# A change to a kernel

A Trainium2 kernel in Tile for eight cores. Each change is traced through the code before it is run; then its result is given, and at the end why.

## The inputs

From the reference program:

~~~python
D_MODEL = 1024
BATCH = 1
SEQ = 512
DEPTH = 2
MEM_LEN = 256
GRID_W = 64
Q_BLOCK = 128
EPS = 1e-6
ATTN_HEADS = 8
ATTN_KV_HEADS = 2
HEAD_DIM = 64
ATTN_Q_W = ATTN_HEADS * HEAD_DIM
ATTN_KV_W = ATTN_KV_HEADS * HEAD_DIM
ROPE_THETA = 10000.0
GMLP_W = 512
GMLP_GROUPS = 4
GMLP_GROUP_W = GMLP_W // GMLP_GROUPS
GMLP_CHUNK = 128
LRU_W = 512
LRU_HEADS = 8
LRU_HEAD_W = LRU_W // LRU_HEADS
CONV_W = 4
LRU_C = 8.0
N_DIR = 2
N_BRANCH = 3
XATTN_HEADS = 4
XATTN_HEAD_DIM = D_MODEL // XATTN_HEADS
D_FF = 2816
MIX_IN_W = ATTN_Q_W + 2 * ATTN_KV_W + 2 * GMLP_W + 2 * LRU_W + N_BRANCH * D_MODEL
MIX_IN_SPLITS = (
    ATTN_Q_W,
    ATTN_Q_W + ATTN_KV_W,
    ATTN_Q_W + 2 * ATTN_KV_W,
    ATTN_Q_W + 2 * ATTN_KV_W + GMLP_W,
    ATTN_Q_W + 2 * ATTN_KV_W + 2 * GMLP_W,
    ATTN_Q_W + 2 * ATTN_KV_W + 2 * GMLP_W + LRU_W,
    ATTN_Q_W + 2 * ATTN_KV_W + 2 * GMLP_W + 2 * LRU_W,
)
kernel_name = "hybrid_gated_parallel_encoder"
_first_inputs = setup_float32
~~~

The reference program's inputs, by name, type and shape, before any split over the cores:

~~~text
x: bfloat16 [1, 512, 1024]
mem: bfloat16 [1, 256, 1024]
ffn1_norm: bfloat16 [2, 1024]
ffn1_w_in: bfloat16 [2, 1024, 5632]
ffn1_w_out: bfloat16 [2, 2816, 1024]
mix_norm: bfloat16 [2, 1024]
w_mix_in: bfloat16 [2, 1024, 5888]
b_gate: bfloat16 [2, 3072]
q_norm: bfloat16 [2, 64]
k_norm: bfloat16 [2, 64]
attn_up: bfloat16 [2, 512, 1024]
gmlp_v_norm: bfloat16 [2, 512]
gmlp_ws: bfloat16 [2, 4, 128, 128]
gmlp_bs: bfloat16 [2, 4, 128]
gmlp_up: bfloat16 [2, 512, 1024]
lru_conv_w: bfloat16 [2, 4, 512]
lru_conv_b: bfloat16 [2, 512]
lru_wa: bfloat16 [2, 2, 8, 64, 64]
lru_ba: bfloat16 [2, 2, 512]
lru_wi: bfloat16 [2, 2, 8, 64, 64]
lru_bi: bfloat16 [2, 2, 512]
lru_lambda: bfloat16 [2, 2, 512]
lru_up: bfloat16 [2, 512, 1024]
w_mix_out: bfloat16 [2, 1024, 1024]
xattn_norm: bfloat16 [2, 1024]
mem_norm: bfloat16 [2, 1024]
xattn_wq: bfloat16 [2, 1024, 1024]
xattn_wkv: bfloat16 [2, 1024, 2048]
xattn_wo: bfloat16 [2, 1024, 1024]
ffn2_norm: bfloat16 [2, 1024]
ffn2_w_in: bfloat16 [2, 1024, 5632]
ffn2_w_out: bfloat16 [2, 2816, 1024]
final_norm: bfloat16 [1024]
~~~

## The kernel

This version passes the check below. Parts that the changes do not touch are left out, as marked.

~~~python
import numpy as np
from concourse import bass, mybir
BF = mybir.dt.bfloat16
F16 = mybir.dt.float16
F32 = mybir.dt.float32
U16 = mybir.dt.uint16
ACT = mybir.ActivationFunctionType
ALU = mybir.AluOpType
AX = mybir.AxisListType
CORES = ("core_a", "core_b", "hbm")
QUADS = ("core_a", "core_b")
L = 2
T = 512
HT = 256
NH = 2
D = 1024
KD = 8
FH = 352
FM = (128, 128, 96)
MEM = 256
EPS = 1e-6
GC1 = 0.7978845608028654
GC2 = 0.7978845608028654 * 0.044715
# ... lines 24 to 61 left out
class _Kernel:
    def __init__(self, tc, ins, out):
        self.tc, self.nc, self.ins, self.out = tc, tc.nc, ins, out
        self.wq = []
        self.todo = []
# ... lines 67 to 69 left out
    def pooled(self, ins):
        if self.pool_last is not None:
            self.tc.add_manual_dep(
                ins.ins,
                self.pool_last.ins.name,
                mybir.DependencyInfo(mybir.DependencyClass.NoSync, mybir.DependencyReason.DATA),
                reason="pool order",
            )
        self.pool_last = ins
        return ins
# ... lines 80 to 100 left out
    def wload(self, out, in_):
# ... lines 102 to 109 left out
        if self.gate is not None:
# ... lines 111 to 117 left out
        self.wq.append(ins)
        for _ in range(2 if len(self.wq) > 4 else 0):
# ... lines 120 to 123 left out
    def setup(self):
        nc, ins, cp = self.nc, self.ins, self.cp
        self.xin = cp.tile([128, 4, 128], BF, name="xin")
        nc.sync.dma_start(out=self.xin[:], in_=ins["x"][0].rearrange("(t p) f -> p t f", p=128))
# ... lines 128 to 134 stand in the diff
        self.ident = cp.tile([128, 128], BF, name="ident")
        nc.vector.memset(idf[:], 1.0)
        nc.gpsimd.affine_select(
# ... lines 138 to 140 left out
        nc.vector.tensor_copy(self.ident[:], idf[:])
        self.ident16 = cp.tile([128, 128], F16, name="ident16")
        nc.vector.tensor_copy(self.ident16[:], idf[:])
        self.ones = cp.tile([128, 1], BF, name="ones")
# ... lines 145 to 147 left out
        ps = self.pt.tile([128, 2], BF, name="ps_rows0", tag="sm")
        nc.tensor.transpose(ps[:], rows0[:], self.ident[0:2, 0:2])
# ... lines 150 to 157 left out
    def pcol(self, key, i=0):
        if key == "ffn1_norm":
            return self.par0[:, i : i + 1]
        c = self.prow[key] + i
        return self.par[:, c : c + 1]
    def param_loads(self):
        nc, ins, cp = self.nc, self.ins, self.cp
# ... lines 165 to 171 left out
        def put(key, cnt, src, cols=slice(0, 128)):
# ... lines 173 to 176 left out
            later(rows[r[key] : r[key] + cnt, cols], src)
        for k in ("mix_norm", "xattn_norm", "ffn2_norm"):
            put(k, 2, ins[k][:, :])
        put("final_norm", 1, ins["final_norm"][:].unsqueeze(0))
# ... lines 181 to 185 left out
        put("mem_norm", 16, ins["mem_norm"][:, :].rearrange("l (k p) -> (l k) p", p=128))
        cw = ins["lru_conv_w"][:, :, :].rearrange("l k c -> (l k) c")
        put("conv_w", 8, cw, lo)
        put("conv_w", 8, cw, hi)
        put("conv_b", 2, ins["lru_conv_b"][:, :], lo)
        put("conv_b", 2, ins["lru_conv_b"][:, :], hi)
        for key, nm in (("ba", "lru_ba"), ("bi", "lru_bi"), ("lam", "lru_lambda")):
            put(key, 2, ins[nm][:, :, :].rearrange("l d c -> l (d c)"))
        put("gvn", 2, ins["gmlp_v_norm"][:, :], lo)
# ... lines 195 to 201 stand in the diff
            later(
                out=self.qg[:, i].rearrange("p l f -> p (l f)"),
                in_=ins[k][:, :].rearrange("l f -> (l f)").partition_broadcast(128),
            )
        self.wst = cp.tile([128, L, 2, 64], BF, name="wst")
        for i, k in enumerate(("lru_wa", "lru_wi")):
            later(out=self.wst[:, :, i], in_=ins[k][:, :, 0].rearrange("l d i o -> (d i) l o"))
        self.wsr = cp.tile([128, L, 128], BF, name="wsr")
        later(out=self.wsr[:], in_=ins["gmlp_ws"][:, 0].rearrange("l p q -> p l q"))
        self.bsr = cp.tile([64, L, 128], BF, name="bsr")
# ... lines 212 to 215 left out
        self.bsb = [self.bsr[:, l] for l in range(L)]
    def param_cols(self):
        nc, cp = self.nc, self.cp
        ps = self.pt.tile([128, 64], BF, name="ps_rows", tag="sm")
        nc.tensor.transpose(ps[:], self.rows[:], self.ident[0:64, 0:64])
        self.par = cp.tile([128, 64], F32, name="par")
        nc.vector.tensor_copy(self.par[:], ps[:])
# ... lines 223 to 248 stand in the diff
        lam = par[:, c : c + 2]
        ab = cp.tile([128, 2], F32, name="lam_abs")
# ... lines 251 to 286 stand in the diff
        nc.gpsimd.memset(self.kT[:], 0.0)
        self.vaug = cp.tile([128, 4, 72], F16, name="vaug")
        nc.gpsimd.memset(self.vaug[:], 0.5)
        self.vn = cp.tile([128, 4, 128], F16, name="vn")
# ... lines 291 to 312 stand in the diff
                for t in range(2):
                    nc.tensor.transpose(pm[:, j, t], memn[:, t, 128 * (k + j) : 128 * (k + j) + 128], self.ident16[:])
            nc.scalar.copy(self.memT[:, k : k + 2], pm[:].rearrange("p j t f -> p j (t f)"))
    def plan(self, us, fn):
        self.todo.append((us, fn))
    def pump(self, us):
        gate = self.cc.last_trigger if self.nsem else None
        while us > 0 and self.todo:
            t, fn = self.todo.pop(0)
            us -= t
            self.gate, gate = gate, None
            fn()
    def load_ffn(self, l, which):
        ins, wp = self.ins, self.wp
        wi = ins[f"ffn{which}_w_in"]
        wo = ins[f"ffn{which}_w_out"]
        src = wi[l].rearrange("(k p) n -> p k n", p=128)
        w = []
        def part(k, j):
            if not w:
                w.append(wp.tile([128, KD, 2, FH], BF, name="win", tag="win", bufs=2))
                w.append(wp.tile([128, 3, D], BF, name="wout", tag="wout", bufs=2))
# ... lines 335 to 341 left out
    def load_mix(self, l):
        ins, wp = self.ins, self.wp
        src = ins["w_mix_in"][l].rearrange("(k p) n -> p k n", p=128)
        w = {}
        def head():
            p = self.psp
            wf = w["f"] = wp.tile([128, KD, 256], BF, name="wfeat", tag="wfeat")
            wt = w["t"] = wp.tile([128, KD, 256], BF, name="wtok", tag="wtok")
# ... lines 350 to 370 left out
        for b, nm in ((1, "gmlp_up"), (0, "attn_up"), (2, "lru_up")):
# ... lines 372 to 374 left out
    def load_kv(self, l):
        w = []
        def part(j):
            src = self.ins["xattn_wkv"][l].rearrange("(k p) n -> p k n", p=128)
            if not w:
                w.append(self.wp.tile([128, KD, 2, 256], BF, name="wkv", tag="wkv"))
# ... lines 381 to 396 left out
    def send(self, dst, src, **pattern):
# ... lines 398 to 400 left out
        inc = cc.remote_dma_broadcast_einops(dst, src, remote_sem=sem, **pattern)
        self.pooled(cc.last_trigger)
        cc.wait_inc(sem, inc or 16, acquire=[dst])
    def sx_a(self, h, gkey, gi, final=False):
# ... lines 405 to 410 left out
        if final:
            xg = self.wk.tile([128, HT], F16, name="xg", tag="xg")
            nc.vector.tensor_scalar(out=xg[:], in0=xr[:], scalar1=g, scalar2=None, op0=ALU.mult)
            pf = self.pt.tile([128, 2, 128], F16, name="ps_f", tag="sm")
# ... lines 415 to 419 left out
        self.xs[h] = sq, pay
# ... lines 421 to 428 left out
    def pre_a(self, h):
# ... lines 430 to 434 left out
        rs = self.wk.tile([128, 2], F32, name="rs", tag="rs", bufs=4)
        self.pow(rs[:], tot[:])
        self.rs[h] = rs
    def pre_b(self, h):
# ... lines 439 to 447 left out
        rb = self.wk.tile([128, HT], F32, name="rb", tag="rb", bufs=3)
        nc.scalar.copy(rb[:], pr[:])
        self.rb[h] = rb
    def xk(self, h, k, sl=slice(0, HT)):
        return self.xall[h][:, k, sl]
    def ffn_mm(self, h, i, w):
        nc, m = self.nc, FM[i]
        win = w[0]
        if i == 0:
            self.hid[h] = self.wk.tile([128, 3, HT], F16, name="hid", tag="hid")
# ... lines 458 to 463 left out
        self.pf[h, i] = p
    def ffn_ev(self, h, i):
        nc, wk, m = self.nc, self.wk, FM[i]
        p, rb, hid = self.pf.pop((h, i)), self.rb[h], self.hid[h]
        v = wk.tile([128, 2, HT], F16, name="ffn_v", tag="ffn_v")
        nc.vector.tensor_tensor(v[0:m], p[0:m], rb[0:m].unsqueeze(1).to_broadcast([m, 2, HT]), op=ALU.mult)
        th = wk.tile([128, HT], F32, name="ffn_th", tag="ffn_th")
# ... lines 471 to 474 left out
    def ffn_out(self, h, s, w):
        nc = self.nc
        wout = w[1]
        if s == 0:
            self.part[h] = self.wk.tile([128, 8, HT], F16, name="part", tag="part")
        part, hid = self.part[h], self.hid[h]
        p = self.pm.tile([128, 2, HT], F32, name="ps_out", tag="mm")
        for j in range(2):
            for i, m in enumerate(FM):
                nc.tensor.matmul(
                    p[:, j], lhsT=wout[0:m, i, 128 * (s + j) : 128 * (s + j) + 128], rhs=hid[0:m, i],
                    start=(i == 0), stop=(i == 2),
                )
        nc.scalar.copy(part[:, s : s + 2], p[:])
        if s == 6:
            self.send(self.a2a[h][:], part[:], rearrange="R p S f -> S p R f")
    def ffn_red(self, h):
        nc = self.nc
        p = self.pt.tile([128, HT], F32, name="ps_red", tag="sm")
# ... lines 494 to 504 stand in the diff
            tail[0]()
        self.ffn_mm(0, 2, w)
        if tail:
            tail[1]()
        self.ffn_ev(0, 2)
        if not tail:
            self.pre_a(1)
# ... lines 512 to 522 stand in the diff
            self.pre_b(1)
# ... lines 524 to 529 stand in the diff
        self.sx_a(0, *gain)
        self.ffn_out(1, 0, w)
        self.ffn_out(1, 2, w)
        self.sx_b(0)
        self.pump(2)
# ... lines 535 to 540 stand in the diff
        def t1():
# ... lines 542 to 557 stand in the diff
        for k in range(KD):
            nc.tensor.matmul(pl[:], lhsT=wf[:, k, 128:256], rhs=self.xk(h, k), start=(k == 0), stop=(k == KD - 1))
        self.pl[h] = pl
    def mix_lxev(self, h):
        nc, pl, rb = self.nc, self.pl[h], self.rb[h]
        nc.vector.tensor_tensor(self.lxp[0:64, 2 + HT * h : 2 + HT * h + HT], pl[0:64], rb[0:64], op=ALU.mult)
        o = 2 + T - HT * (h + 1)
        nc.vector.tensor_tensor(self.lxp[64:128, o : o + HT][:, ::-1], pl[64:128], rb[64:128], op=ALU.mult)
    def mix_tok(self, h, t, w):
        nc, wt = self.nc, w["t"]
        if t == 0:
            self.ptok[h] = self.pm.tile([128, 2, 256], F32, name="ps_tok", tag="mm")
        for k in range(KD):
            nc.tensor.matmul(
                self.ptok[h][:, t], lhsT=self.xk(h, k, slice(128 * t, 128 * t + 128)), rhs=wt[:, k],
                start=(k == 0), stop=(k == KD - 1),
            )
    def mix_gu(self, h, w):
        nc, wf = self.nc, w["f"]
        pg = self.pm.tile([128, HT], F32, name="ps_gu", tag="mm")
        for k in range(KD):
            nc.tensor.matmul(pg[:], lhsT=wf[:, k, 0:128], rhs=self.xk(h, k), start=(k == 0), stop=(k == KD - 1))
        self.pg[h] = pg
    def mix_tokev(self, h):
        nc = self.nc
        tk = self.tk[h] = self.wk.tile([128, 2, 256], F32, name="tok", tag="tok")
        for t in range(2):
            nc.scalar.activation(tk[:, t], self.ptok[h][:, t], ACT.Copy, scale=self.rs[h][:, t : t + 1])
    def qk_a(self, l, h):
        nc, wk, tk = self.nc, self.wk, self.tk[h]
        tt = slice(2 * h, 2 * h + 2)
        qk_in = tk[:, :, 0:128].rearrange("p t (c f) -> p t c f", c=2)
        sq = wk.tile([128, 2, 2, 64], F32, name="qk_sq", tag="qk_sq", bufs=1)
        nc.scalar.activation(sq[:], qk_in, ACT.Square)
        t1 = self.t1[h] = wk.tile([128, 2, 2, 64], F32, name="qk_t1", tag="qk_t1")
        nc.vector.tensor_tensor(t1[:], qk_in, self.GC[l][:, tt], op=ALU.mult)
        rq0 = wk.tile([128, 4], F32, name="qk_rs", tag="qk_rs")
        nc.vector.reduce_sum(rq0[:], sq[:].rearrange("p t c f -> p (t c) f"), axis=AX.X)
        nc.vector.tensor_scalar(out=rq0[:], in0=rq0[:], scalar1=1.0 / 64, scalar2=EPS, op0=ALU.mult, op1=ALU.add)
        rq = self.rq[h] = wk.tile([128, 2, 2], F32, name="qk_rq", tag="qk_rq")
        self.pow(rq[:].rearrange("p t c -> p (t c)"), rq0[:])
        nc.scalar.copy(self.vaug[:, tt, 0:64], tk[:, :, 128:192])
        b = wk.tile([128, 2, 2, 64], F32, name="qk_b", tag="qk_b")
        for s in range(2):
            ia = tk[:, :, 0:128].rearrange("p t (e s f) -> p t e s f", s=2, f=16)[:, :, :, 1 - s]
            ga = self.GS[l][:, tt].rearrange("p t c (g s f) -> p t (c g) s f", g=2, s=2)[:, :, :, s]
            oa = b[:].rearrange("p t c (g s f) -> p t (c g) s f", g=2, s=2)[:, :, :, s]
            nc.vector.tensor_tensor(oa, ia, ga, op=ALU.mult)
        nc.vector.tensor_tensor(t1[:], t1[:], b[:], op=ALU.add)
    def qk_b(self, h):
        nc = self.nc
        qk = self.wk.tile([128, 2, 128], F16, name="qk_o", tag="qk_o")
        nc.vector.tensor_tensor(
            qk[:].rearrange("p t (c f) -> p t c f", c=2), self.t1[h][:],
            self.rq[h][:].unsqueeze(3).to_broadcast([128, 2, 2, 64]), op=ALU.mult,
        )
        pq = self.pt.tile([128, 2, 128], F16, name="ps_qT", tag="sm")
        for t in range(2):
            nc.tensor.transpose(pq[:, t], qk[:, t], self.ident16[:])
        hs = slice(HT * h, HT * h + HT)
# ... lines 618 to 624 stand in the diff
        self.gelu_b(g2[:], self.tk[h][:, :, 192:256], self.gva[h])
        gsq = wk.tile([128, 2, 64], F32, name="gv_sq", tag="gv_sq")
        nc.vector.tensor_tensor(gsq[:], g2[:], g2[:], op=ALU.mult)
        gss = wk.tile([128, 2], F32, name="gv_ss", tag="gv_ss")
        nc.vector.reduce_sum(gss[:], gsq[:], axis=AX.X)
        self.send(self.gall[h][:], gss[:], repeat="R p f -> S p R f")
        self.g2v[h] = g2
    def gu_s(self, h):
# ... lines 633 to 642 stand in the diff
        nc.vector.reduce_sum(tot[:], self.gall[h][:].rearrange("p r t -> p t r"), axis=AX.X)
        nc.vector.tensor_scalar(out=tot[:], in0=tot[:], scalar1=1.0 / 2048, scalar2=EPS, op0=ALU.mult, op1=ALU.add)
        rv = wk.tile([128, 2], F32, name="grv", tag="grv")
        self.pow(rv[:], tot[:])
        self.grv[h] = rv
    def gmlp_b(self, l, h):
        nc, wk = self.nc, self.wk
        rv = self.grv[h]
        ps = self.pt.tile([128, 2, 128], F32, name="ps_sv", tag="sm")
        for t in range(2):
            tt = 2 * h + t
            nc.vector.tensor_scalar(
                out=self.vn[:, tt, 0:64], in0=self.g2v[h][:, t], scalar1=rv[:, t : t + 1], scalar2=0.5, op0=ALU.mult, op1=ALU.mult
            )
            nc.tensor.matmul(ps[:, t], lhsT=self.vn[:, tt], rhs=self.wsT[l][:], start=True, stop=True)
        sv = wk.tile([64, 2, 128], F16, name="gsv", tag="gsv")
        c = self.prow["gvn"] + l
        nc.vector.scalar_tensor_tensor(
            sv[:], in0=ps[0:64], scalar=self.par[0:64, c : c + 1], in1=self.bsb[l][:].unsqueeze(1).to_broadcast([64, 2, 128]),
            op0=ALU.mult, op1=ALU.add,
        )
        pay = wk.tile([64, HT], F16, name="gpay", tag="gpay")
        nc.vector.tensor_tensor(pay[:], sv[:].rearrange("p t f -> p (t f)"), self.g2u[h][0:64], op=ALU.mult)
        self.send(self.br[1][h][:], pay[:], repeat="R (p j) f -> S (R p) j f", sizes={"p": 16, "j": 4})
    def at_s(self, qb):
        nc = self.nc
        qs = self.qT[:, 128 * qb : 128 * qb + 128]
        p1 = self.pm.tile([128, T], F32, name="ps_s1", tag="mm")
        nc.tensor.matmul(p1[:], lhsT=qs, rhs=self.kT[:], start=True, stop=True)
        nm = self.nm[qb] = self.wk.tile([128, 1], BF, name="nm", tag="nm", bufs=4)
        nc.vector.reduce_max(nm[:], p1[:], axis=AX.X, negate=True)
    def at_p(self, qb):
        nc = self.nc
        qs = self.qT[:, 128 * qb : 128 * qb + 128]
        p2 = self.pm.tile([128, 4, 128], F32, name="ps_s2", tag="mm")
        for kb in range(4):
            nc.tensor.matmul(p2[:, kb], lhsT=self.kT[:, 128 * kb : 128 * kb + 128], rhs=qs, start=True, stop=False)
            nc.tensor.matmul(p2[:, kb], lhsT=self.nm[qb][:].to_broadcast([128, 128]), rhs=self.ident[:], start=False, stop=True)
        self.p2[qb] = p2
    def at_e(self, qb):
        pT = self.pT[qb] = self.wk.tile([128, 4, 128], F16, name="pT", tag="pT")
        self.nc.scalar.activation(pT[:], self.p2[qb][:], ACT.Exp)
    def at_o(self, qb):
        nc, wk = self.nc, self.wk
        h, t = qb // 2, qb % 2
        po = self.pt.tile([128, 72], F32, name="ps_o", tag="sm")
        for kb in range(4):
            nc.tensor.matmul(po[:], lhsT=self.pT[qb][:, kb], rhs=self.vaug[:, kb], start=(kb == 0), stop=(kb == 3))
        rc = wk.tile([128, 1], F32, name="att_rc", tag="att_rc")
        nc.vector.reciprocal(rc[:], po[:, 64:65])
        on = self.on[qb] = wk.tile([128, 64], F16, name="att_o", tag="att_o")
        nc.vector.tensor_scalar(out=on[:], in0=po[:, 0:64], scalar1=rc[:], scalar2=None, op0=ALU.mult)
    def at_t(self, qb):
        h, t = qb // 2, qb % 2
        if t == 0:
            self.poT[h] = self.pt.tile([64, 2, 128], F16, name="ps_oT", tag="sm")
        self.nc.tensor.transpose(self.poT[h][:, t], self.on[qb][:], self.ident16[:])
    def at_send(self, h):
        pay = self.wk.tile([64, HT], F16, name="apay", tag="apay")
        self.nc.vector.tensor_copy(pay[:], self.poT[h][:].rearrange("p t f -> p (t f)"))
        self.send(self.br[0][h][:], pay[:], repeat="R (p j) f -> S (R p) j f", sizes={"p": 16, "j": 4})
    def lru_conv(self, l):
        nc = self.nc
        px = self.pm.tile([128, T], F32, name="ps_cv", tag="mm")
        for j in range(5):
            nc.tensor.matmul(px[:], lhsT=self.dg[l][:, j], rhs=self.lxp[:, j : j + T], start=(j == 0), stop=(j == 4))
        xc = self.xc = self.wk.tile([128, T], F16, name="xc", tag="xcb", bufs=1)
        nc.scalar.activation(xc[:], px[:], ACT.Identity, bias=self.pcol("conv_b", l))
    def lru_gate(self, l, i):
        nc, key = self.nc, ("ba", "bi")[i]
        p = self.pm.tile([128, T], F32, name="ps_ri", tag="mm")
        nc.tensor.matmul(p[:], lhsT=self.wab[l][:, i], rhs=self.xc[:], start=True, stop=True)
        t = self.th[i] = self.wk.tile([128, T], F32, name=f"th{key}", tag="th" + key, bufs=1)
        cb = self.prow[key] + l
        nc.scalar.activation(t[:], p[:], ACT.Tanh, scale=0.5, bias=self.hpar[:, cb : cb + 1])
    def lru_az(self, l):
        nc, thr = self.nc, self.th[0]
        sp, msp = self.sp4[:, l : l + 1], self.msp4[:, l : l + 1]
# ... lines 721 to 735 stand in the diff
        hh = self.hh = self.wk.tile([128, T], F32, name="lru_h", tag="thba", bufs=1)
        nc.vector.tensor_tensor_scan(out=hh[:], data0=self.la[:], data1=u[:], initial=0.0, op0=ALU.mult, op1=ALU.add)
    def lru_pay(self, h):
        nc, wk, hh = self.nc, self.wk, self.hh
        lo, hi = slice(0, 64), slice(64, 128)
        o = T - HT * (h + 1)
        s = wk.tile([128, HT], F16, name="lru_s", tag="lru_s", bufs=1)
        nc.vector.tensor_tensor(s[hi], hh[lo, HT * h : HT * h + HT], hh[hi, o : o + HT][:, ::-1], op=ALU.add)
        pay = wk.tile([128, HT], F16, name="lpay", tag="lpay")
        nc.vector.tensor_tensor(pay[hi], s[hi], self.g2u[h][hi], op=ALU.mult)
        self.send(self.br[2][h][:], pay[hi], repeat="R (p j) f -> S (R p) j f", sizes={"p": 16, "j": 4})
    def gate_mm(self, h, b, w):
        nc, wg = self.nc, w["g"]
        if b == 0:
            self.gt[h] = self.wk.tile([128, 3, HT], F16, name="gt", tag="gt")
        p = self.pm.tile([128, HT], F32, name="ps_g", tag="mm")
        for k in range(KD):
            nc.tensor.matmul(p[:], lhsT=wg[:, k, b], rhs=self.xk(h, k), start=(k == 0), stop=(k == KD - 1))
        nc.vector.tensor_tensor(self.gt[h][:, b], p[:], self.rb[h][:], op=ALU.mult)
# ... lines 755 to 759 left out
    def up(self, h, b, w):
        nc = self.nc
        if b == 1:
            self.mg[h] = self.wk.tile([128, 3, HT], F16, name="mg", tag="mg")
# ... lines 764 to 766 left out
        nc.vector.scalar_tensor_tensor(self.mg[h][:, b], in0=self.gt[h][:, b], scalar=1.0, in1=p[:], op0=ALU.add, op1=ALU.mult)
    def merge(self, h):
        nc, m = self.nc, self.mg[h]
        nc.vector.tensor_tensor(m[:, 1], m[:, 1], m[:, 2], op=ALU.add)
        pay = self.wk.tile([128, HT], F16, name="mpay", tag="mpay")
        nc.vector.tensor_tensor(pay[:], m[:, 0], m[:, 1], op=ALU.add)
        self.send(self.mall[h][:], pay[:], repeat="R p f -> S p R f")
    def mix_out(self, h, w):
        nc, wm = self.nc, w["o"]
        p = self.pm.tile([128, HT], F32, name="ps_mo", tag="mm")
        for k in range(KD):
            nc.tensor.matmul(p[:], lhsT=wm[:, k], rhs=self.mall[h][:, k], start=(k == 0), stop=(k == KD - 1))
        nc.vector.scalar_tensor_tensor(self.xres[h][:], in0=p[:], scalar=0.25, in1=self.xres[h][:], op0=ALU.mult, op1=ALU.add)
    def mix(self, l, w, tail, w_kv):
        self.pre_a(0)
        self.mix_lx(0, w)
        self.mix_tok(0, 0, w)
        self.pre_b(0)
# ... lines 785 to 805 stand in the diff
        self.pre_b(1)
# ... lines 807 to 861 stand in the diff
            for b in (1, 2, 0):
                self.up(h, b, w)
            self.merge(h)
            self.pump(1)
        for h in range(NH):
            self.mix_out(h, w)
            self.sx_a(h, "xattn_norm", l)
            self.sx_b(h)
            self.pump(2)
# ... lines 871 to 879 stand in the diff
        pk = self.pm.tile([128, 2, MEM], F32, name="ps_xk", tag="mm")
        for m in range(2):
            for k in range(KD):
                nc.tensor.matmul(pk[:, m], lhsT=wkv[:, k, 0, 128 * m : 128 * m + 128], rhs=mg[:, k], start=(k == 0), stop=(k == KD - 1))
        xk = wk.tile([128, 2, MEM], F16, name="xk", tag="xk")
        nc.scalar.copy(xk[:], pk[:])
        pv = self.pm.tile([128, 2, 256], F32, name="ps_xv", tag="mm")
        for m in range(2):
            for k in range(KD):
                nc.tensor.matmul(pv[:, m], lhsT=mg[:, k, 128 * m : 128 * m + 128], rhs=wkv[:, k, 1], start=(k == 0), stop=(k == KD - 1))
# ... lines 890 to 902 stand in the diff
                nc.tensor.matmul(pq[:, m], lhsT=wq[:, k, 128 * m : 128 * m + 128], rhs=hq[:, k], start=(k == 0), stop=(k == KD - 1))
        sc = wk.tile([128, 1], F32, name="xsc", tag="xsc")
        nc.vector.tensor_scalar(out=sc[:], in0=self.rs[h][:, bass.ds(self.vpar, 1)], scalar1=1.0 / 16, scalar2=None, op0=ALU.mult)
        q = wk.tile([128, 2, 128], F16, name="xq", tag="xq")
        nc.scalar.copy(q[:], pq[:])
        self.xst[h] = sc, q
    def xs1(self, h):
        nc, wk = self.nc, self.wk
        sc, q = self.xst[h]
        xk, xv = self.xkv
        ps = self.pm.tile([128, MEM], F32, name="ps_xs", tag="mm")
        for m in range(2):
            nc.tensor.matmul(ps[:], lhsT=q[:, m], rhs=xk[:, m], start=(m == 0), stop=(m == 1))
        nm = wk.tile([128, 2], F32, name="xnm", tag="xnm")
        nc.vector.reduce_max(nm[:, 0:1], ps[:], axis=AX.X, negate=True)
        nc.vector.tensor_tensor(nm[:, 0:1], nm[:, 0:1], sc[:], op=ALU.mult)
        P = self.xP[h] = wk.tile([128, MEM], F16, name="xP", tag="xP")
        sm = wk.tile([128, 1], F32, name="xsm", tag="xsm")
        nc.scalar.activation(P[:], ps[:], ACT.Exp, scale=sc[:], bias=nm[:, 0:1], accum_out=sm[:])
        nc.vector.reciprocal(sm[:], sm[:])
        nc.vector.tensor_scalar(out=P[:], in0=P[:], scalar1=sm[:], scalar2=None, op0=ALU.mult)
    def xo(self, h):
        nc, wk = self.nc, self.wk
        xk, xv = self.xkv
        P = self.xP[h]
        pp = self.pt.tile([128, 2, 128], F16, name="ps_xT", tag="sm")
        for m in range(2):
            nc.tensor.transpose(pp[:, m], P[:, 128 * m : 128 * m + 128], self.ident16[:])
        PT = wk.tile([128, 2, 128], F16, name="xPT", tag="xPT")
        nc.vector.tensor_copy(PT[:], pp[:])
        po = self.pt.tile([128, 2, 128], F32, name="ps_xo", tag="sm")
# ... lines 934 to 937 left out
        nc.scalar.copy(pay[:], po[:])
        self.send(
# ... lines 940 to 946 stand in the diff
        self.pump(1)
        self.xs1(1)
        self.xo(1)
        self.pump(1)
        for h in range(NH):
# ... lines 952 to 954 left out
            self.pump(2)
    def xattn_out(self, h, w):
# ... lines 957 to 959 left out
        for k in range(KD):
            hd, d = k // 2, k % 2
            nc.tensor.matmul(p[:], lhsT=wo[:, k], rhs=self.oall[h][:, 2 * hd : 2 * hd + 2, d], start=(k == 0), stop=(k == KD - 1))
        nc.vector.tensor_tensor(self.xres[h][:], self.xres[h][:], p[:].rearrange("p s f -> p (s f)"), op=ALU.add)
    def finish(self, h):
        nc = self.nc
        self.pre_a(h)
        rs = self.rs[h]
# ... lines 968 to 974 left out
    def run(self):
        tc, nc = self.tc, self.nc
        with (
            tc.sbuf_pool(name="const", bufs=1) as cp,
            tc.sbuf_pool(name="wts", bufs=1) as wp,
            tc.sbuf_pool(name="work", bufs=2) as wk,
            tc.psum_pool(name="pmm", bufs=5) as pm,
            tc.psum_pool(name="psm", bufs=3) as pt,
        ):
            self.cp, self.wp, self.wk, self.pm, self.pt = cp, wp, wk, pm, pt
# ... lines 985 to 989 left out
            self.gall = [cp.tile([128, 8, 2], F32, name=f"gall{h}") for h in two]
            self.br = [[cp.tile([128, 4, HT], F16, name=f"br{b}_{h}") for h in two] for b in range(3)]
# ... lines 992 to 998 stand in the diff
            with tc.collective(replica_groups=[list(range(8))], shared_outs=shared, sems=52) as cc:
                self.cc = cc
                self.body()
    def body(self):
# ... lines 1003 to 1005 left out
        self.setup()
        vp = nc.vector.partition_id()
# ... lines 1008 to 1033 stand in the diff
            if more:
                w_mix = self.load_mix(l + 1)
                w_kv = self.load_kv(l + 1)
            self.xattn(l, w_x)
# ... lines 1038 to 1044 stand in the diff
        tail[0]()
        tail[1]()
        self.finish(1)
# ... lines 1048 to 1050 left out
~~~

## The check

Each version is built for the chip and then run in the instruction-level simulator with its race detector on. The run must end, and the outputs must be finite and agree with the reference within bounds. A version can fail by a data race, a semaphore race, a deadlock, NaN or inf, wrong values, a read of memory that it has not written, or a refusal by the build. The simulator fills memory that was never written with NaN and refuses most reads of bytes that still belong to an earlier tile. Tile gives a tile its slot at its first write; tiles of one tag take their slots in the order in which the code first writes them, while other ready work may be reordered; a deadlock over slots is found when the kernel is built.

## Change 1, to the kernel above

~~~diff
--- before.py
+++ after.py
@@ -128,7 +128,7 @@
         rows0 = cp.tile([2, 128], BF, name="rows0")
         nc.scalar.dma_start(out=rows0[:], in_=ins["ffn1_norm"][:, :])
         self.psp = nc.sync.partition_id()
-        warm = cp.tile([128, 1], F32, name="warm")
+        warm = self.warm = cp.tile([128, 1], F32, name="warm")
         nc.vector.memset(warm[:], 0.0)
         nc.scalar.activation(warm[:], warm[:], ACT.Tanh)
         idf = cp.tile([128, 128], F32, name="idf")
@@ -195,7 +195,7 @@
         assert n <= 64
         self.prow = r
         rope = nc.inline_tensor(_rope_tables(), name="rope_tab")
-        self.rt = self.wk.tile([128, 4, 2, 64], F32, name="rt", tag="lru_a", bufs=1)
+        self.rt = cp.tile([128, 4, 2, 64], F32, name="rt")
         later(self.rt[:], rope[:, :, :].rearrange("(t p) c f -> p t c f", p=128))
         self.qg = cp.tile([128, 2, L, 64], BF, name="qg")
         for i, k in enumerate(("q_norm", "k_norm")):
@@ -223,26 +223,14 @@
         nc.vector.tensor_scalar(out=self.par[:, 0:7], in0=self.par[:, 0:7], scalar1=1.0 / 16, scalar2=None, op0=ALU.mult)
         self.hpar = cp.tile([128, 64], F32, name="hpar")
         nc.vector.tensor_scalar(out=self.hpar[:], in0=self.par[:], scalar1=0.5, scalar2=None, op0=ALU.mult)
-    def param_prep(self):
-        nc, cp = self.nc, self.cp
-        par, rt = self.par, self.rt
+    def param_once(self):
+        nc, cp, par = self.nc, self.cp, self.par
         nc.vector.tensor_scalar(out=self.qg[:, 0], in0=self.qg[:, 0], scalar1=0.125, scalar2=None, op0=ALU.mult)
-        qs = cp.tile([128, 2, L, 64], BF, name="qgs")
+        qs = self.qs = cp.tile([128, 2, L, 64], BF, name="qgs")
         qv = self.qg[:].rearrange("p i l (b s f) -> p (i l b) s f", b=2, s=2)
         sv = qs[:].rearrange("p i l (b s f) -> p (i l b) s f", b=2, s=2)
         for s in range(2):
             nc.vector.tensor_copy(sv[:, :, s], qv[:, :, 1 - s])
-        self.GC, self.GS = [], []
-        for l in range(L):
-            gc = cp.tile([128, 4, 2, 64], F32, name=f"gc{l}")
-            gs = cp.tile([128, 4, 2, 64], F32, name=f"gs{l}")
-            for j, (g, q) in enumerate(((gc, self.qg), (gs, qs))):
-                for i in range(2):
-                    nc.vector.tensor_tensor(
-                        g[:, :, i], rt[:, :, j], q[:, i, l].unsqueeze(1).to_broadcast([128, 4, 64]), op=ALU.mult
-                    )
-            self.GC.append(gc)
-            self.GS.append(gs)
         self.sp4 = cp.tile([128, 2], F32, name="sp4")
         self.msp4 = cp.tile([128, 2], F32, name="msp4")
         c = self.prow["lam"]
@@ -251,36 +239,16 @@
         nc.vector.scalar_tensor_tensor(ab[:], in0=lam, scalar=-1.0, in1=lam, op0=ALU.mult, op1=ALU.max)
         nc.scalar.activation(ab[:], ab[:], ACT.Exp, scale=-1.0)
         nc.scalar.activation(ab[:], ab[:], ACT.Ln, bias=1.0)
-        mx = cp.tile([128, 2], F32, name="lam_mx")
+        nc.scalar.activation(self.warm[:], self.warm[:], ACT.Tanh)
+        mx = self.lmx = cp.tile([128, 2], F32, name="lam_mx")
         nc.vector.tensor_scalar(out=mx[:], in0=lam, scalar1=-1.0, scalar2=0.0, op0=ALU.mult, op1=ALU.max)
-        nc.vector.tensor_tensor(mx[:], mx[:], ab[:], op=ALU.add)
-        nc.vector.tensor_scalar(out=self.sp4[:], in0=mx[:], scalar1=4.0, scalar2=None, op0=ALU.mult)
-        nc.vector.tensor_scalar(out=self.msp4[:], in0=mx[:], scalar1=-4.0, scalar2=None, op0=ALU.mult)
-        pw = cp.tile([128, L, 5], F32, name="convp")
-        nc.vector.memset(pw[:], 0.0)
-        self.dg = []
-        for l in range(L):
-            c = self.prow["conv_w"] + 4 * l
-            nc.vector.tensor_copy(pw[0:64, l, 0:4], par[0:64, c : c + 4])
-            for i in range(4):
-                nc.vector.tensor_copy(pw[64:128, l, 4 - i : 5 - i], par[64:128, c + i : c + i + 1])
-            dg = cp.tile([128, 5, 128], F16, name=f"convd{l}")
-            for j in range(5):
-                nc.vector.tensor_scalar(out=dg[:, j], in0=self.ident16[:], scalar1=pw[:, l, j : j + 1], scalar2=None, op0=ALU.mult)
-            self.dg.append(dg)
+        self.lab = ab
         wb = cp.tile([128, L, 2, 128], BF, name="wab")
         nc.gpsimd.memset(wb[:], 0.0)
         for d in range(2):
             p = slice(64 * d, 64 * d + 64)
             nc.vector.tensor_copy(wb[p, :, :, p], self.wst[p])
         self.wab = [wb[:, l] for l in range(L)]
-        self.wsT = []
-        for l in range(L):
-            pw = self.pt.tile([128, 128], BF, name="ps_ws", tag="sm")
-            nc.tensor.transpose(pw[:], self.wsr[:, l], self.ident[:])
-            wt = cp.tile([128, 128], BF, name=f"wsT{l}")
-            nc.scalar.copy(wt[:], pw[:])
-            self.wsT.append(wt)
         self.qT = cp.tile([128, T], F16, name="qT")
         self.kT = cp.tile([128, T], F16, name="kT")
         nc.gpsimd.memset(self.qT[:], 0.0)
@@ -291,22 +259,55 @@
         nc.gpsimd.memset(self.vn[:], 0.0)
         self.lxp = cp.tile([128, T + 4], F16, name="lxp")
         nc.gpsimd.memset(self.lxp[:], 0.0)
+        self.pw = cp.tile([128, L, 5], F32, name="convp")
+        nc.gpsimd.memset(self.pw[:], 0.0)
+        self.GC, self.GS, self.dg, self.wsT = {}, {}, {}, {}
+    def param_lam(self):
+        nc, mx = self.nc, self.lmx
+        nc.vector.tensor_tensor(mx[:], mx[:], self.lab[:], op=ALU.add)
+        nc.vector.tensor_scalar(out=self.sp4[:], in0=mx[:], scalar1=4.0, scalar2=None, op0=ALU.mult)
+        nc.vector.tensor_scalar(out=self.msp4[:], in0=mx[:], scalar1=-4.0, scalar2=None, op0=ALU.mult)
+    def param_rope(self, l):
+        nc, cp, rt = self.nc, self.cp, self.rt
+        gc = self.GC[l] = cp.tile([128, 4, 2, 64], F32, name=f"gc{l}")
+        gs = self.GS[l] = cp.tile([128, 4, 2, 64], F32, name=f"gs{l}")
+        for j, (g, q) in enumerate(((gc, self.qg), (gs, self.qs))):
+            for i in range(2):
+                nc.vector.tensor_tensor(
+                    g[:, :, i], rt[:, :, j], q[:, i, l].unsqueeze(1).to_broadcast([128, 4, 64]), op=ALU.mult
+                )
+    def param_conv(self, l):
+        nc, cp, par, pw = self.nc, self.cp, self.par, self.pw
+        c = self.prow["conv_w"] + 4 * l
+        nc.vector.tensor_copy(pw[0:64, l, 0:4], par[0:64, c : c + 4])
+        nc.vector.tensor_copy(pw[64:128, l, 1:5][:, ::-1], par[64:128, c : c + 4])
+        dg = self.dg[l] = cp.tile([128, 5, 128], F16, name=f"convd{l}")
+        for j in range(5):
+            nc.vector.tensor_scalar(out=dg[:, j], in0=self.ident16[:], scalar1=pw[:, l, j : j + 1], scalar2=None, op0=ALU.mult)
+        p = self.pt.tile([128, 128], BF, name="ps_ws", tag="sm")
+        nc.tensor.transpose(p[:], self.wsr[:, l], self.ident[:])
+        wt = self.wsT[l] = cp.tile([128, 128], BF, name=f"wsT{l}")
+        nc.scalar.copy(wt[:], p[:])
     def mem_load(self):
         self.mem = self.wk.tile([128, 2, D], BF, name="mem", tag="outt", bufs=1)
         self.wload(self.mem[:], self.ins["mem"][0].rearrange("(t p) f -> p t f", p=128))
-    def mem_prep(self):
+    def mem_sq(self):
         nc, cp, wk, mem = self.nc, self.cp, self.wk, self.mem
-        ss = cp.tile([128, 2], F32, name="mem_ss")
+        ss = self.mem_ss = cp.tile([128, 2], F32, name="mem_ss")
         sc = wk.tile([128, D], BF, name="mem_sq", tag="t4", bufs=1)
         for t in range(2):
             nc.scalar.activation(sc[:], mem[:, t], ACT.Square, accum_out=ss[:, t : t + 1])
+    def mem_norm(self):
+        nc, cp, wk, mem, ss = self.nc, self.cp, self.wk, self.mem, self.mem_ss
         nc.vector.tensor_scalar(out=ss[:], in0=ss[:], scalar1=1.0 / D, scalar2=EPS, op0=ALU.mult, op1=ALU.add)
         rs = cp.tile([128, 2], F32, name="mem_rs")
         self.pow(rs[:], ss[:])
-        memn = wk.tile([128, 2, D], F16, name="memn", tag="part")
+        memn = self.memn = wk.tile([128, 2, D], F16, name="memn", tag="part")
         for t in range(2):
             nc.vector.tensor_scalar(out=memn[:, t], in0=mem[:, t], scalar1=rs[:, t : t + 1], scalar2=None, op0=ALU.mult)
-        self.memT = cp.tile([128, KD, MEM], F16, name="memT")
+    def mem_T(self):
+        nc, memn = self.nc, self.memn
+        self.memT = self.cp.tile([128, KD, MEM], F16, name="memT")
         for k in range(0, KD, 2):
             pm = self.pt.tile([128, 2, 2, 128], F16, name="ps_mem", tag="sm")
             for j in range(2):
@@ -494,11 +495,16 @@
         for r in range(8):
             nc.tensor.matmul(p[:], lhsT=self.ident16[:], rhs=self.a2a[h][:, r], start=(r == 0), stop=(r == 7))
         nc.vector.scalar_tensor_tensor(self.xres[h][:], in0=p[:], scalar=0.25, in1=self.xres[h][:], op0=ALU.mult, op1=ALU.add)
-    def ffn(self, w, gain, tail=None, aside=None):
+    def ffn(self, w, gain, tail=None, aside=()):
         self.pre_a(0)
+        aside = dict(aside)
+        def side(key):
+            if key in aside:
+                aside[key]()
         self.ffn_mm(0, 0, w)
         self.pre_b(0)
         self.ffn_ev(0, 0)
+        side("ev00")
         self.ffn_mm(0, 1, w)
         self.ffn_ev(0, 1)
         if tail:
@@ -512,11 +518,12 @@
             self.ffn_mm(1, 0, w)
             self.pre_b(1)
             self.ffn_ev(1, 0)
+        side("out0")
         for s in range(0, 8, 2):
             self.ffn_out(0, s, w)
+            side(f"out0{s}")
         self.pump(2)
-        if aside:
-            aside()
+        side("a2a0")
         if tail:
             self.pre_a(1)
             self.ffn_mm(1, 0, w)
@@ -524,6 +531,7 @@
             self.ffn_ev(1, 0)
         self.ffn_mm(1, 1, w)
         self.ffn_ev(1, 1)
+        side("ev11")
         self.ffn_mm(1, 2, w)
         self.ffn_ev(1, 2)
         self.ffn_red(0)
@@ -535,6 +543,7 @@
         self.ffn_out(1, 4, w)
         self.ffn_out(1, 6, w)
         self.pump(2)
+        side("end")
         def t0():
             self.ffn_red(1)
             self.sx_a(1, *gain)
@@ -542,16 +551,22 @@
             self.sx_b(1)
             self.pump(3)
         return t0, t1
-    def gelu_a(self, src, shape, tag):
+    def gelu_a(self, src, shape, tag, eng=None):
         nc = self.nc
         a = self.wk.tile([128] + shape, F32, name="g_a", tag="g_a" + tag)
-        nc.scalar.activation(a[:], src, ACT.Square)
-        nc.vector.tensor_scalar(out=a[:], in0=a[:], scalar1=GC2, scalar2=GC1, op0=ALU.mult, op1=ALU.add)
-        nc.vector.tensor_tensor(a[:], a[:], src, op=ALU.mult)
-        nc.scalar.activation(a[:], a[:], ACT.Tanh)
+        nc.scalar.activation(a[:], src, ACT.Square, scale=GC2 ** 0.5)
         return a
-    def gelu_b(self, out, src, a):
-        self.nc.vector.scalar_tensor_tensor(out, in0=a[:], scalar=1.0, in1=src, op0=ALU.add, op1=ALU.mult)
+    def gelu_m(self, src, a, eng):
+        i = eng.scalar_tensor_tensor(a[:], in0=a[:], scalar=GC1, in1=src, op0=ALU.add, op1=ALU.mult)
+        if eng is self.nc.gpsimd:
+            self.pooled(i)
+    def gelu_t(self, a):
+        self.nc.scalar.activation(a[:], a[:], ACT.Tanh)
+    def gelu_b(self, out, src, a, eng=None):
+        eng = eng or self.nc.vector
+        i = eng.scalar_tensor_tensor(out, in0=a[:], scalar=1.0, in1=src, op0=ALU.add, op1=ALU.mult)
+        if eng is self.nc.gpsimd:
+            self.pooled(i)
     def mix_lx(self, h, w):
         nc, wf = self.nc, w["f"]
         pl = self.pm.tile([128, HT], F32, name="ps_lx", tag="mm")
@@ -618,7 +633,11 @@
         nc.vector.tensor_copy(self.kT[0:64, hs], pq[64:128].rearrange("p t f -> p (t f)"))
         nc.scalar.copy(self.qT[0:64, hs], pq[0:64].rearrange("p t f -> p (t f)"))
     def gv_a(self, h):
-        self.gva[h] = self.gelu_a(self.tk[h][:, :, 192:256], [2, 64], "v")
+        src = self.tk[h][:, :, 192:256]
+        self.gva[h] = self.gelu_a(src, [2, 64], "v")
+        self.gelu_m(src, self.gva[h], self.nc.vector)
+    def gv_t(self, h):
+        self.gelu_t(self.gva[h])
     def gv_b(self, h):
         nc, wk = self.nc, self.wk
         g2 = wk.tile([128, 2, 64], F32, name="gv2", tag="gv2")
@@ -633,10 +652,14 @@
         gs = self.gus[h] = self.wk.tile([128, HT], F32, name="gu_s", tag="gu_s")
         self.nc.vector.tensor_tensor(gs[:], self.pg[h][:], self.rb[h][:], op=ALU.mult)
     def gu_a(self, h):
-        self.gua[h] = self.gelu_a(self.gus[h][:], [HT], "u")
+        src = self.gus[h][:]
+        self.gua[h] = self.gelu_a(src, [HT], "u")
+        self.gelu_m(src, self.gua[h], self.nc.gpsimd)
+    def gu_t(self, h):
+        self.gelu_t(self.gua[h])
     def gu_b(self, h):
         g2u = self.g2u[h] = self.wk.tile([128, HT], F16, name="g2u", tag="g2u")
-        self.gelu_b(g2u[:], self.gus[h][:], self.gua[h])
+        self.gelu_b(g2u[:], self.gus[h][:], self.gua[h], self.nc.gpsimd)
     def gmlp_a(self, h):
         nc, wk = self.nc, self.wk
         tot = wk.tile([128, 2], F32, name="gtot", tag="gtot")
@@ -721,15 +744,17 @@
         a = self.la = self.wk.tile([128, T], F32, name="lru_a", tag="lru_a", bufs=1)
         nc.scalar.activation(a[:], thr[:], ACT.Exp, scale=msp, bias=msp)
         nc.scalar.activation(thr[:], thr[:], ACT.Tanh, scale=sp, bias=sp)
+        u = self.lu = self.wk.tile([128, T], F32, name="lru_u", tag="lru_u", bufs=1)
+        self.pooled(nc.gpsimd.tensor_tensor(u[:], a[:], a[:], op=ALU.mult))
     def lru_u(self):
-        nc, thr, a = self.nc, self.th[0], self.la
-        u = self.lu = self.wk.tile([128, T], F32, name="lru_u", tag="lru_u", bufs=1)
-        nc.vector.tensor_tensor(u[:], a[:], a[:], op=ALU.mult)
+        nc, thr, u = self.nc, self.th[0], self.lu
         nc.vector.scalar_tensor_tensor(u[:], in0=u[:], scalar=1.0, in1=thr[:], op0=ALU.add, op1=ALU.mult)
         nc.scalar.activation(u[:], u[:], ACT.Sqrt, scale=0.25)
     def lru_ix(self):
         thi = self.th[1]
-        self.nc.vector.scalar_tensor_tensor(thi[:], in0=thi[:], scalar=1.0, in1=self.xc[:], op0=ALU.add, op1=ALU.mult)
+        self.pooled(
+            self.nc.gpsimd.scalar_tensor_tensor(thi[:], in0=thi[:], scalar=1.0, in1=self.xc[:], op0=ALU.add, op1=ALU.mult)
+        )
     def lru_scan(self):
         nc, u = self.nc, self.lu
         nc.vector.tensor_tensor(u[:], u[:], self.th[1][:], op=ALU.mult)
@@ -785,21 +810,22 @@
         self.mix_tok(0, 1, w)
         self.mix_lxev(0)
         self.mix_tokev(0)
+        tail[0]()
         self.mix_gu(0, w)
-        self.qk_a(l, 0)
-        tail[0]()
-        self.gu_s(0)
-        self.qk_b(0)
-        self.gate_mm(0, 0, w)
         tail[1]()
         self.gv_a(0)
+        self.gu_s(0)
         self.gu_a(0)
-        self.gate_mm(0, 1, w)
+        self.gv_t(0)
+        self.qk_a(l, 0)
+        self.gu_t(0)
         self.gv_b(0)
         self.gu_b(0)
+        self.gate_mm(0, 0, w)
+        self.qk_b(0)
+        self.gate_mm(0, 1, w)
         self.gate_mm(0, 2, w)
         self.gate_th(l, 0)
-        self.memg(l)
         self.pre_a(1)
         self.mix_lx(1, w)
         self.mix_tok(1, 0, w)
@@ -807,55 +833,57 @@
         self.mix_tok(1, 1, w)
         self.mix_lxev(1)
         self.mix_tokev(1)
+        self.lru_conv(l)
         self.mix_gu(1, w)
-        self.qk_a(l, 1)
-        self.lru_conv(l)
         self.gmlp_a(0)
         self.gv_a(1)
         self.lru_gate(l, 0)
+        self.gv_t(1)
+        self.qk_a(l, 1)
+        self.gmlp_b(l, 0)
         self.lru_gate(l, 1)
+        self.gu_s(1)
+        self.lru_az(l)
+        self.lru_ix()
         self.qk_b(1)
-        self.lru_az(l)
         self.gv_b(1)
+        self.gu_a(1)
         self.pump(1)
-        self.lru_ix()
         self.at_s(0)
         self.at_s(1)
+        self.gate_mm(1, 0, w)
+        self.gu_t(1)
         self.lru_u()
         self.at_p(0)
-        self.gu_s(1)
-        self.gmlp_b(l, 0)
-        self.pump(1)
-        self.at_p(1)
+        self.gu_b(1)
         self.at_s(2)
         self.at_s(3)
+        self.at_p(1)
+        self.gate_mm(1, 1, w)
+        self.gmlp_a(1)
+        self.gate_mm(1, 2, w)
         self.lru_scan()
         self.at_e(0)
+        self.at_p(2)
+        self.gmlp_b(l, 1)
+        self.pump(1)
         self.at_o(0)
-        self.gu_a(1)
+        self.at_e(1)
+        self.at_p(3)
+        self.lru_pay(0)
         self.at_t(0)
-        self.at_e(1)
         self.at_o(1)
-        self.gu_b(1)
+        self.at_e(2)
+        self.lru_pay(1)
         self.at_t(1)
-        self.lru_pay(0)
-        self.lru_pay(1)
         self.at_send(0)
-        self.pump(1)
-        self.at_p(2)
-        self.at_e(2)
-        self.at_p(3)
+        self.at_o(2)
         self.at_e(3)
-        self.at_o(2)
         self.at_t(2)
         self.at_o(3)
         self.at_t(3)
-        self.gmlp_a(1)
         self.at_send(1)
-        self.gmlp_b(l, 1)
         self.pump(1)
-        for b in range(3):
-            self.gate_mm(1, b, w)
         self.gate_th(l, 1)
         self.xattn_kv(l, w_kv)
         for h in range(NH):
@@ -871,9 +899,7 @@
     def memg(self, l):
         mg = self.mgm = self.wk.tile([128, KD, MEM], F16, name="memg", tag="outt", bufs=1)
         for k in range(KD):
-            self.nc.vector.tensor_scalar(
-                out=mg[:, k], in0=self.memT[:, k], scalar1=self.pcol("mem_norm", KD * l + k), scalar2=None, op0=ALU.mult
-            )
+            self.nc.scalar.activation(mg[:, k], self.memT[:, k], ACT.Copy, scale=self.pcol("mem_norm", KD * l + k))
     def xattn_kv(self, l, w):
         nc, wk, mg = self.nc, self.wk, self.mgm
         (wkv,) = w
@@ -890,13 +916,15 @@
         xv = wk.tile([128, 2, 256], F16, name="xv", tag="xv")
         nc.scalar.copy(xv[:], pv[:])
         self.xkv = (xk, xv)
-    def xq(self, h, w):
-        nc, wk, wq = self.nc, self.wk, w["q"]
+    def xh(self, h):
+        nc = self.nc
         off = self.voff
-        hq = wk.tile([128, KD, 128], F16, name="hq", tag="hq")
+        hq = self.hq[h] = self.wk.tile([128, KD, 128], F16, name="hq", tag="hq")
         for k in range(0, KD, 4):
             nc.vector.tensor_copy(hq[:, k : k + 4], self.xall[h][:, k : k + 4, bass.ds(off, 128)])
         self.pre_a(h)
+    def xq(self, h, w):
+        nc, wk, wq, hq = self.nc, self.wk, w["q"], self.hq[h]
         pq = self.pm.tile([128, 2, 128], F32, name="ps_xq", tag="mm")
         for m in range(2):
             for k in range(KD):
@@ -940,7 +968,9 @@
             self.a2a[h][:], pay[:].rearrange("p d f -> p (d f)"), repeat="R p f -> S p R f"
         )
     def xattn(self, l, w):
+        self.xh(0)
         self.xq(0, w)
+        self.xh(1)
         self.xs1(0)
         self.xq(1, w)
         self.xo(0)
@@ -992,7 +1022,7 @@
             shared = [t[:] for t in (*self.xall, *self.a2a, *self.gall)]
             shared += [t[:] for b in self.br for t in b]
             for nm in (
-                "rs rb xs hid pf part pl ptok pg tk t1 rq gva g2v gus gua g2u grv nm p2 pT on poT th gt mg xst xP".split()
+                "rs rb xs hid pf part pl ptok pg tk t1 rq gva g2v gus gua g2u grv nm p2 pT on poT th gt mg xst xP hq".split()
             ):
                 setattr(self, nm, {})
             self.nsem = 0
@@ -1008,26 +1038,38 @@
         self.vpar = nc.vector.snap(vp % 2)
         self.voff = nc.vector.snap((vp % 2) * 128)
         w_f1 = self.load_ffn(0, 1)
-        self.plan(1.5, self.mem_load)
+        self.todo.insert(4, (1.5, self.mem_load))
         w_mix = self.load_mix(0)
         w_kv = self.load_kv(0)
         w_x = self.load_xattn(0)
         w_f2 = self.load_ffn(0, 2)
         self.param_loads()
-        self.pump(2.2)
+        self.pump(4.4)
         for h in two:
             self.sx_a(h, "ffn1_norm", 0)
             self.sx_b(h)
         self.pump(13)
         assert not self.small
-        def prep():
+        def early():
             self.param_cols()
-            self.param_prep()
-            self.mem_prep()
+            self.param_once()
+        def late():
+            self.param_lam()
+            self.param_conv(0)
+        first = {
+            "ev00": self.mem_sq,
+            "out0": self.mem_norm,
+            "out00": early,
+            "out06": lambda: self.param_rope(0),
+            "a2a0": self.mem_T,
+            "ev11": late,
+            "end": lambda: self.memg(0),
+        }
+        second = {"ev11": lambda: (self.param_rope(1), self.param_conv(1)), "end": lambda: self.memg(1)}
         tail = None
         for l in range(L):
             more = l + 1 < L
-            tail = self.ffn(w_f1, ("mix_norm", l), tail, prep if l == 0 else None)
+            tail = self.ffn(w_f1, ("mix_norm", l), tail, first if l == 0 else ())
             if more:
                 w_f1 = self.load_ffn(l + 1, 1)
             self.mix(l, w_mix, tail, w_kv)
@@ -1038,7 +1080,7 @@
             if more:
                 w_x = self.load_xattn(l + 1)
                 w_f2n = self.load_ffn(l + 1, 2)
-            tail = self.ffn(w_f2, ("ffn1_norm", l + 1) if more else ("final_norm", 0, True))
+            tail = self.ffn(w_f2, ("ffn1_norm", l + 1) if more else ("final_norm", 0, True), None, second if more else ())
             if more:
                 w_f2 = w_f2n
         self.finish(0)
~~~

### Trace

1. Hunks in order.
- `warm` is kept as `self.warm`; `rt` moves from work tag `lru_a` to the const pool.
- `param_prep` splits into `param_once`, `param_lam`, `param_rope(l)` and `param_conv(l)`. `GC`, `GS`, `dg`, `wsT` become dicts; `pw` becomes `self.pw`, cleared on gpsimd.
- `mem_prep` splits into `mem_sq` (tag `t4`), `mem_norm` (tag `part`) and `mem_T` (PSUM tag `sm`).
- `ffn` gets keyed `side` calls.
- `gelu_a` splits into `gelu_a`, `gelu_m`, `gelu_t`; `gelu_m` and `gelu_b` run partly on gpsimd.
- `lru_az` and `lru_ix` put work on gpsimd.
- `mix` is reordered; `memg` leaves it and runs on ScalarE.
- `xq` splits into `xh` and `xq`, with a new dict `hq`.
- `body` moves `mem_load` forward, pumps 4.4 instead of 2.2, and passes `first` and `second`.

2. `rt`: does layer 1 still find the table? `param_rope(1)` runs in layer 0's second ffn, after `lru_az(0)` has written a `lru_a` tile. In the old place the table would still hold that tag's only slot then. The new line `self.rt = cp.tile(...)` gives it a buffer of its own of 4*2*64*4 = 2048 bytes per partition. The total cannot be formed from the printed lines and the growth is small.

3. Who writes each moved name before its first read? In the first ffn the calls run ev00 `mem_sq`, out0 `mem_norm`, out00 `early`, out06 `param_rope(0)`, a2a0 `mem_T`, ev11 `late`, end `memg(0)`. The keys match: `f"out0{s}"` gives out00, out02, out04, out06.
`early` calls `param_cols` (writes `par`, `hpar`) and then `param_once` (writes `qs`, `lab`, `lmx`, `pw`, `wab` and the empty dicts). `param_rope(0)` reads `qs` and `rt`; `param_lam` reads `lmx` and `lab`; `param_conv(0)` reads `pw`, `par`, `wsr`. `memg(0)` reads `memT` and `par`. Each follows its writer. Layer 1 gets its tables from `second`, given at l = 0 because `more` is true, before `mix(1)`. At l = 1 both ffn calls receive `()`, and `dict(())` is empty.

4. Is `mem` loaded by ev00? `self.todo.insert(4, (1.5, self.mem_load))` puts it behind at most four parts. Two pumps of 4.4 and 13 precede the ffn, against 2.2 and 13 with the load behind all the ffn parts before. The parts' costs are left out, but four parts would have to exhaust 17.4 for the load to be missed. The name `self.mem` would then be absent, which the previous order, with all parts ahead of it, makes implausible. `assert not self.small` depends on the number of `wload` calls, and the larger budget can only issue more.

5. Tag `part`, two slots. `memn` is now first written at out0, before `part[0]` at `ffn_out(0, 0)`. Slots: `memn` and `part[0]` take the two. The third, `part[1]`, needs one of them released; the last readers of `memn` are the transposes of `mem_T` at a2a0, ahead of `ffn_out(1, 0)`. Sizes agree: 2*1024*2 = 4096 = 8*256*2. No cycle arises.

6. Tag `outt`, one slot. `mem` is last read in `mem_norm`, and `memg(0)` writes at end. `memg(1)` at the end of layer 0's second ffn takes the slot from `memg(0)`, whose last reader is `xattn_kv(0)` in `mix(0)`. The last one is read in `xattn_kv(1)`, before anything in `finish`. The Python name `mgm` changes only after that reader has been traced.

7. `param_conv` arithmetic. The old loop wrote column 4-i from tap i, for i = 0..3: columns 4, 3, 2, 1. The slice `1:5` reversed visits 4, 3, 2, 1 for the same taps. Column 4 below partition 64 and column 0 above stay zero through `nc.gpsimd.memset(self.pw[:], 0.0)`. The tile is SBUF, so GpSimd may write it.

8. Gelu arithmetic. Square with scale GC2**0.5 gives GC2*x²; `gelu_m` gives (GC2*x² + GC1)*x; Tanh follows, and `gelu_b` gives (tanh+1)*x. This equals the old chain. Every `_a` has its `_t` before `_b`: h = 0 runs gv_a, gu_a, gv_t, gu_t, gv_b, gu_b; h = 1 runs gv_a, gv_t, gv_b, then gu_a, gu_t, gu_b, with gu_s(1) earlier.

9. Are the GpSimd operands legal? The Trainium skill's PSUM page says GpSimd can never touch PSUM. `gu_a` passes `self.gus[h][:]`, the SBUF tile filled by `gu_s` on VectorE from `pg`. `lru_ix` uses `thi` and `xc`, and the squaring uses `a` and `u`, all from the work pool. The gv path reads SBUF `tk` and stays on VectorE. The Trainium skill does not say whether `scalar_tensor_tensor` runs on GpSimd; this remains the legality risk.

10. Can Pool work race? The GPSIMD page warns that consecutive Pool instructions are no barrier between different Q7 cores. Here each core reads only its own partitions, and the in-place steps have a ScalarE tanh between the two gelu halves. Cross-engine uses of `u`, `thi`, `g2u` are ordinary tile dependencies with generated semaphores. `pooled` adds edges from later to earlier Pool work in code order, alongside the triggers, so no edge points backwards. Every core runs the same order.

11. `mix` PSUM, tag `mm`, five banks. `pg(1)` stays live across `ri0` and `ri1` until `gu_s(1)`; `pl`, `ptok`, `px` are evacuated before that. From `at_p(0)`: `p2[0]` live, two s1 tiles pass, `p2[1]` joins, `ps_g` b = 1 and 2 come and go, `at_e(0)` frees `p2[0]`, then `p2[2]`, `at_e(1)`, `p2[3]`, `at_e(2)`, `at_e(3)`. At most three long-lived banks are needed. In tag `sm`, `poT[0]` lives from `at_t(0)` to `at_send(0)` beside one `po` and fits three.

12. `mix` work tags. `pT` has two slots: at_e and at_o alternate, so each tile is read before the tile two later. `att_o` likewise, and `nm` has four for four blocks. `hh` takes tag `thba` from `thr`, last read in `lru_u`, before `lru_scan`. `lru_u` has its writer in `lru_az` and readers until the scan. `lru_conv` follows `mix_lxev(1)`; `at_s(0)` follows `qk_b(1)`; `gmlp_b(l, 1)` follows `gmlp_a(1)` and `gu_b(1)`.

13. Could a remote write hit a buffer still being read? `gall[1]` read in `gmlp_a(1)` feeds `grv` and then the `br` payload. `xall[1]` read by `gate_mm(1, b)` feeds `gt` and then the `mall` payload, which every peer needs before it can rewrite `xall[1]`. `xall[h]` in `xh` is copied to `hq`, which feeds the `a2a` payload. The chains that release these buffers survive the reorder; the number of sends is unchanged.

14. `xh`: `hq` is added to the dict list, two slots hold both halves, and `rs` with four slots holds both `pre_a` results until each `xq`. `memg` on ScalarE uses `ACT.Copy` with a per-partition fp32 scale in SBUF; the ScalarE page allows pointer scales.

15. Weighing. No fault was followed to a failure. The riskiest new access is the GpSimd read in `gelu_m`, closed by `src = self.gus[h][:]`, an SBUF tile; the slot handover of `memn` is closed by `mem_T` standing ahead of `ffn_out(1, 0)`. What remains is the GpSimd operation's support and the unseen lines. The forecast is a pass.

Verdict before the run: it passes the check (chance of passing: 82 in 100).

### Result

The version was refused by the build.

~~~text
ValueError: I-690: Engine Pool is invalid for TensorScalarPtr instruction. Must be DVE. A scalar_tensor_tensor runs only on the Vector engine (DVE), and the compiler refuses the program. Use nc.vector.scalar_tensor_tensor
~~~

## Trying a fix

The message refuses a scalar_tensor_tensor, built as TensorScalarPtr, on engine Pool: it must run on DVE. Steps 9 and 15 left exactly this open. The change brings three such places: `gu_a` passes `self.nc.gpsimd` to `gelu_m`, `gu_b` passes it to `gelu_b`, and `lru_ix` calls `self.nc.gpsimd.scalar_tensor_tensor`. In traced order `gu_a(0)` comes first; the others would meet the same refusal. That their operands lie in SBUF does not help, since the operation itself is refused. This repair puts all three on VectorE, as the message asks. Changing the engine at those places keeps the split gelu steps and the new `mix` order. The GpSimd squaring in `lru_az` is a `tensor_tensor`, a different operation that the Trainium skill's GPSIMD page describes on that engine, so it stays.

~~~diff
--- before.py
+++ after.py
@@ -655,10 +655,10 @@
         src = self.gus[h][:]
         self.gua[h] = self.gelu_a(src, [HT], "u")
-        self.gelu_m(src, self.gua[h], self.nc.gpsimd)
+        self.gelu_m(src, self.gua[h], self.nc.vector)
     def gu_t(self, h):
         self.gelu_t(self.gua[h])
     def gu_b(self, h):
         g2u = self.g2u[h] = self.wk.tile([128, HT], F16, name="g2u", tag="g2u")
-        self.gelu_b(g2u[:], self.gus[h][:], self.gua[h], self.nc.gpsimd)
+        self.gelu_b(g2u[:], self.gus[h][:], self.gua[h], self.nc.vector)
     def gmlp_a(self, h):
         nc, wk = self.nc, self.wk
@@ -753,7 +753,5 @@
     def lru_ix(self):
         thi = self.th[1]
-        self.pooled(
-            self.nc.gpsimd.scalar_tensor_tensor(thi[:], in0=thi[:], scalar=1.0, in1=self.xc[:], op0=ALU.add, op1=ALU.mult)
-        )
+        self.nc.vector.scalar_tensor_tensor(thi[:], in0=thi[:], scalar=1.0, in1=self.xc[:], op0=ALU.add, op1=ALU.mult)
     def lru_scan(self):
         nc, u = self.nc, self.lu
~~~

All three refused instructions now run on VectorE, where the earlier kernel already used this operation, and no GpSimd scalar_tensor_tensor remains in the printed lines. The patch adds no tile and no byte, and Tile supplies the new engine waits. The refusal may have hidden a later fault: the 2048 bytes of `rt`, a slot wait in the reordered `mix`, or the GpSimd square. Slot orders were followed without a cycle, so a pass is likely. Chance of passing: 82 in 100.

The patched version passed the check.

The run confirms that the build accepts the program once the three calls name VectorE; the patched version was not run on a chip. It cures the fault and gives up the change's move of these three to GpSimd, keeping the `tensor_tensor` square there. The message reports one refusal; that the other two calls would meet it follows from its rule, since no run tested a hunk alone. The branches `if eng is self.nc.gpsimd` are now dead.

## Why change 1 failed

The rule that decides the case comes from the build's message: the operation itself is bound to one engine, whatever memory its operands lie in. Before the change, `gelu_b` and `lru_ix` issued it through `self.nc.vector`, and that choice of engine protected them. `gelu_m` is new with the change.

On a chip. The build refuses this version, so no program exists and nothing reaches a chip.

The trace in hindsight. Step 9 stood at the right place: it wrote that "this remains the legality risk", and settled only the operands' memory.

Step 15 still listed "the GpSimd operation's support" as what remains, yet it called the access "closed by `src = self.gus[h][:]`, an SBUF tile". That line answers only the PSUM rule. It says nothing about which engine has the instruction.

The printed code offered a warning, though not the rule. In the passing kernel's printed lines every `scalar_tensor_tensor` is on `nc.vector`, while the tile operations called on `nc.gpsimd` are `memset` and `affine_select`. Change 1 was therefore introducing an operation on an engine where the printed lines never used it, at three places. An open question about support at three sites did not justify 82. Once those three places were mended, the patched version passed, so no second fault lay behind the refusal for this check.

To carry over. When a change moves an operation from `nc.vector` to `nc.gpsimd`, check for each call that Pool accepts that very instruction, apart from whether its operands lie in SBUF. On Pool a `scalar_tensor_tensor` is refused, where this kernel's `tensor_tensor` square builds.
